# A change to a kernel

A Trainium2 kernel in raw Bass for eight cores. Each change is traced through the code before it is run; then its result is given, and at the end why.

## The reference

~~~python
import jax, jax.numpy as jnp
from jax import lax
import numpy as np
D_MODEL = 2048
BATCH = 8
SEQ = 2048
DEPTH = 4
CHUNK = 64
QBLK = 128
EPS = 1e-6
A_HEADS = 8
A_NOPE = 128
A_ROPE = 64
A_VDIM = 128
A_QLORA = 512
A_KVLORA = 256
ROPE_THETA = 10000.0
B_HEADS = 8
B_HDIM = 128
B_PREV = 8
B_BAND = (B_PREV + 1) * CHUNK
REL_CLIP = 128
SG_WIDTH = D_MODEL
SG_GROUPS = 8
SG_LEN = 128
A_WIDTH = A_HEADS * A_VDIM
B_WIDTH = B_HEADS * B_HDIM
AB_WIDTH = A_WIDTH + B_WIDTH
AB_IN = A_QLORA + A_KVLORA + A_ROPE + 3 * B_WIDTH + AB_WIDTH
N_EVEN = (DEPTH + 1) // 2
N_ODD = DEPTH // 2
kernel_name = "hybrid_mla_bandattn_gmlp_sandwich_adaln"
def rmsnorm(x, g):
    xf = x.astype(jnp.float32)
    y = xf * lax.rsqrt(jnp.mean(xf * xf, axis=-1, keepdims=True) + EPS)
    return y.astype(x.dtype) * g
def layernorm(x, g, b):
    xf = x.astype(jnp.float32)
    mu = jnp.mean(xf, axis=-1, keepdims=True)
    var = jnp.mean(jnp.square(xf - mu), axis=-1, keepdims=True)
    return ((xf - mu) * lax.rsqrt(var + EPS)).astype(x.dtype) * g + b
def rope(x, pos):
    half = x.shape[-1] // 2
    freqs = ROPE_THETA ** (-jnp.arange(half, dtype=jnp.float32) / half)
    ang = pos[:, None] * freqs[None, :]
    cos = jnp.cos(ang)[:, None, :].astype(x.dtype)
    sin = jnp.sin(ang)[:, None, :].astype(x.dtype)
    x1, x2 = x[..., :half], x[..., half:]
    return jnp.concatenate([x1 * cos - x2 * sin, x1 * sin + x2 * cos], axis=-1)
def chunk_causal_attention(q, k, v):
    bsz, s_len, h, dk = q.shape
    nb = s_len // QBLK
    scale = dk ** -0.5
    qb = q.reshape(bsz, nb, QBLK, h, dk).swapaxes(0, 1)
    kchunk = jnp.arange(s_len) // CHUNK
    def one(args):
        qi, i = args
        s = jnp.einsum('bqhd,bkhd->bhqk', qi, k, preferred_element_type=jnp.float32) * scale
        qchunk = (i * QBLK + jnp.arange(QBLK)) // CHUNK
        mask = kchunk[None, :] <= qchunk[:, None]
        p = jax.nn.softmax(jnp.where(mask, s, -jnp.inf), axis=-1)
        return jnp.einsum('bhqk,bkhd->bqhd', p.astype(v.dtype), v)
    o = lax.map(one, (qb, jnp.arange(nb)))
    return o.swapaxes(0, 1).reshape(bsz, s_len, h, v.shape[-1])
def chunk_band_attention(q, k, v, rel_table):
    bsz, s_len, h, d = q.shape
    nc = s_len // CHUNK
    scale = d ** -0.5
    pad = ((0, 0), (B_PREV * CHUNK, 0), (0, 0), (0, 0))
    kp = jnp.pad(k, pad)
    vp = jnp.pad(v, pad)
    rel = (B_PREV * CHUNK + jnp.arange(CHUNK))[:, None] - jnp.arange(B_BAND)[None, :]
    bias = rel_table[:, jnp.clip(rel, -REL_CLIP, REL_CLIP) + REL_CLIP].astype(jnp.float32)
    def one(i):
        qi = lax.dynamic_slice_in_dim(q, i * CHUNK, CHUNK, axis=1)
        kb = lax.dynamic_slice_in_dim(kp, i * CHUNK, B_BAND, axis=1)
        vb = lax.dynamic_slice_in_dim(vp, i * CHUNK, B_BAND, axis=1)
        s = jnp.einsum('bqhd,bkhd->bhqk', qi, kb, preferred_element_type=jnp.float32) * scale + bias[None]
        valid = (i - B_PREV) * CHUNK + jnp.arange(B_BAND) >= 0
        p = jax.nn.softmax(jnp.where(valid[None, None, None, :], s, -jnp.inf), axis=-1)
        return jnp.einsum('bhqk,bkhd->bqhd', p.astype(vb.dtype), vb)
    o = lax.map(one, jnp.arange(nc))
    return o.swapaxes(0, 1).reshape(bsz, s_len, h, d)
def mla_band_mixer(h, w_in, g_q, w_uq, g_kv, w_ukv, rel_table, w_out, pos):
    bsz, s_len, _ = h.shape
    z = h @ w_in
    o1 = A_QLORA
    o2 = o1 + A_KVLORA
    o3 = o2 + A_ROPE
    o4 = o3 + B_WIDTH
    o5 = o4 + B_WIDTH
    o6 = o5 + B_WIDTH
    cq, ckv, kr, bq, bk, bv, gate = jnp.split(z, [o1, o2, o3, o4, o5, o6], axis=-1)
    q = (rmsnorm(cq, g_q) @ w_uq).reshape(bsz, s_len, A_HEADS, A_NOPE + A_ROPE)
    q = jnp.concatenate([q[..., :A_NOPE], rope(q[..., A_NOPE:], pos)], axis=-1)
    kv = (rmsnorm(ckv, g_kv) @ w_ukv).reshape(bsz, s_len, A_HEADS, A_NOPE + A_VDIM)
    kr = rope(kr[:, :, None, :], pos)
    k = jnp.concatenate([kv[..., :A_NOPE], jnp.broadcast_to(kr, (bsz, s_len, A_HEADS, A_ROPE))], axis=-1)
    oa = chunk_causal_attention(q, k, kv[..., A_NOPE:]).reshape(bsz, s_len, A_WIDTH)
    shp = (bsz, s_len, B_HEADS, B_HDIM)
    ob = chunk_band_attention(bq.reshape(shp), bk.reshape(shp), bv.reshape(shp), rel_table)
    ob = ob.reshape(bsz, s_len, B_WIDTH)
    y = jnp.concatenate([oa, ob], axis=-1) * jax.nn.silu(gate)
    return y @ w_out
def spatial_gating_mixer(h, w_in, ln_g, ln_b, w_s, b_s, w_out):
    bsz, s_len, _ = h.shape
    u, v, gate = jnp.split(h @ w_in, 3, axis=-1)
    v = layernorm(v, ln_g, ln_b)
    n = s_len // SG_LEN
    dg = SG_WIDTH // SG_GROUPS
    v = v.reshape(bsz, n, SG_LEN, SG_GROUPS, dg)
    cpos = jnp.arange(SG_LEN) // CHUNK
    mask = cpos[None, :] <= cpos[:, None]
    ws = jnp.where(mask[None], w_s, jnp.zeros((), w_s.dtype))
    sv = jnp.einsum('gij,bnjgd->bnigd', ws, v) + b_s.T[:, :, None]
    y = u * sv.reshape(bsz, s_len, SG_WIDTH) * jax.nn.silu(gate)
    return y @ w_out
def setup_inputs(seed: int = 0) -> dict:
    key = jax.random.key(seed)
    ks = jax.random.split(key, 20)
    f32 = jnp.float32
    nrm = lambda k, shp, s: jax.random.normal(k, shp, f32) * s
    return {
        "x": nrm(ks[0], (BATCH, SEQ, D_MODEL), 1.0),
        "c": nrm(ks[1], (BATCH, D_MODEL), 1.0),
        "w_mod": nrm(ks[2], (DEPTH, D_MODEL, 3 * D_MODEL), 0.5 * D_MODEL ** -0.5),
        "b_mod": nrm(ks[3], (DEPTH, 3 * D_MODEL), 0.01),
        "g_pre": 1.0 + nrm(ks[4], (DEPTH, D_MODEL), 0.05),
        "g_post": 1.0 + nrm(ks[5], (DEPTH, D_MODEL), 0.05),
        "ab_w_in": nrm(ks[6], (N_EVEN, D_MODEL, AB_IN), D_MODEL ** -0.5),
        "a_g_q": 1.0 + nrm(ks[7], (N_EVEN, A_QLORA), 0.05),
        "a_w_uq": nrm(ks[8], (N_EVEN, A_QLORA, A_HEADS * (A_NOPE + A_ROPE)), A_QLORA ** -0.5),
        "a_g_kv": 1.0 + nrm(ks[9], (N_EVEN, A_KVLORA), 0.05),
        "a_w_ukv": nrm(ks[10], (N_EVEN, A_KVLORA, A_HEADS * (A_NOPE + A_VDIM)), A_KVLORA ** -0.5),
        "b_rel_bias": nrm(ks[11], (N_EVEN, B_HEADS, 2 * REL_CLIP + 1), 0.5),
        "ab_w_out": nrm(ks[12], (N_EVEN, AB_WIDTH, D_MODEL), AB_WIDTH ** -0.5),
        "sg_w_in": nrm(ks[13], (N_ODD, D_MODEL, 3 * SG_WIDTH), D_MODEL ** -0.5),
        "sg_ln_g": 1.0 + nrm(ks[14], (N_ODD, SG_WIDTH), 0.05),
        "sg_ln_b": nrm(ks[15], (N_ODD, SG_WIDTH), 0.01),
        "sg_w_s": nrm(ks[16], (N_ODD, SG_GROUPS, SG_LEN, SG_LEN), 0.5 * SG_LEN ** -0.5),
        "sg_b_s": 1.0 + nrm(ks[17], (N_ODD, SG_GROUPS, SG_LEN), 0.05),
        "sg_w_out": nrm(ks[18], (N_ODD, SG_WIDTH, D_MODEL), SG_WIDTH ** -0.5),
    }
def reference(x, c, w_mod, b_mod, g_pre, g_post, ab_w_in, a_g_q, a_w_uq, a_g_kv, a_w_ukv,
              b_rel_bias, ab_w_out, sg_w_in, sg_ln_g, sg_ln_b, sg_w_s, sg_b_s, sg_w_out):
    pos = jnp.arange(x.shape[1], dtype=jnp.float32)
    cs = jax.nn.silu(c)
    for l in range(DEPTH):
        mod = cs @ w_mod[l] + b_mod[l]
        shift, scale, gate = jnp.split(mod[:, None, :], 3, axis=-1)
        h = rmsnorm(x, g_pre[l]) * (1 + scale) + shift
        i = l // 2
        if l % 2 == 0:
            y = mla_band_mixer(h, ab_w_in[i], a_g_q[i], a_w_uq[i], a_g_kv[i], a_w_ukv[i],
                               b_rel_bias[i], ab_w_out[i], pos)
        else:
            y = spatial_gating_mixer(h, sg_w_in[i], sg_ln_g[i], sg_ln_b[i], sg_w_s[i],
                                     sg_b_s[i], sg_w_out[i])
        x = x + gate * rmsnorm(y, g_post[l])
    return x
~~~

## The kernel

This version passes the check below. Parts that the changes do not touch are left out, as marked.

~~~python
import numpy as np
from contextlib import ExitStack
import concourse.bass as bass
import concourse.mybir as mybir
from concourse.bass_utils import run_bass_kernel_spmd
F32 = mybir.dt.float32
BF16 = mybir.dt.bfloat16
AF = mybir.ActivationFunctionType
ALU = mybir.AluOpType
AX = mybir.AxisListType
S = 2048
D = 2048
DEPTH = 4
EPS = 1e-6
NEG = -30000.0
CE = ("pe", "act", "dve", "pool")
class Tok:
    __slots__ = ("name", "w", "r", "closed", "pr", "psum", "at", "hold")
    ALL = []
    def __init__(self, name, psum=False):
        self.name = name
        self.psum = psum
        self.reset()
        Tok.ALL.append(self)
    def reset(self):
        self.w = {}
        self.r = {}
        self.pr = {}
        self.closed = False
        self.at = 0
        self.hold = 0
# ... lines 32 to 35 left out
class Prog:
# ... lines 37 to 76 left out
    def op(self, eng, fn, r=(), w=(), wp=(), sig=True, dma=False, wl=False):
# ... lines 78 to 111 left out
        for t in wp:
            _merge(waits, t.r)
            if not t.closed:
                _merge(waits, t.pr)
        if eng == "pe":
            waits.pop("pe", None)
        elif xs:
# ... lines 119 to 130 left out
            else:
                waits.pop(eng, None)
# ... lines 133 to 142 left out
        else:
            pr, pw, pwp = self.pend[eng]
# ... lines 145 to 159 left out
        self.stream[eng].append((waits, fn, inc))
        if self.hook is not None and not wl and not self.pend["pe"][0]:
            self.hook()
    def emit(self, eng, e):
        seen = {}
        for waits, fn, inc in self.stream[eng]:
# ... lines 166 to 170 left out
            if fn is not None:
                ins = fn(e)
                if inc is not None:
# ... lines 174 to 176 left out
def build(depth=DEPTH, stop=None):
    Tok.ALL = []
    nc = bass.Bass("TRN2", target_bir_lowering=False)
    def din(name, shape, dt=F32):
        return nc.dram_tensor(name, list(shape), dt, kind="ExternalInput").ap()
    def dscr(name, shape, dt):
        return nc.dram_tensor(name, list(shape), dt).ap()
    x_in = din("x", [S, D])
    ccol = din("ccol", [128, 16])
    w_mod = din("w_mod", [4, D, 6144])
    b_mod = din("b_mod", [4, 6144])
# ... lines 188 to 196 stand in the diff
    crep = din("crep", [128, 16])
    ab_w_out = din("ab_w_out", [2, D, D])
    sg_w_in = din("sg_w_in", [2, D, 6144])
    lng_col = din("lng_col", [128, 32])
    lnb_col = din("lnb_col", [128, 32])
    sg_w_s = din("sg_w_s", [2, 8, 128, 128])
# ... lines 203 to 209 stand in the diff
    QN = dscr("QN", [8, 128, S], BF16)
    QR = dscr("QR", [4, 128, S], BF16)
    KN = dscr("KN", [8, 128, S], BF16)
    VA = dscr("VA", [S, 1024], BF16)
    BQ = dscr("BQ", [8, 128, S], BF16)
    BK = dscr("BK", [8, 128, S], BF16)
    BV = dscr("BV", [S, 1024], BF16)
    GT = dscr("GT", [S, D], BF16)
    UG = dscr("UG", [16, 128, S], BF16)
    VR = dscr("VR", [S, D], F32)
    es = ExitStack()
    with es:
        def sb(name, shape, dt):
            return es.enter_context(nc.sbuf_tensor(name, list(shape), dt))
        A = sb("A", [128, 16 * 2048], BF16)
        A3 = A[:].rearrange("p (k t) -> p k t", t=2048)
        AR = sb("AR", [128, 142 * 512], BF16)
        WB = [AR[:, 8192 * i:8192 * (i + 1)] for i in range(4)]
        SL = [AR[:, 32768 + 4096 * i:32768 + 4096 * (i + 1)] for i in range(8)]
        HB = [AR[:, 65536 + 2048 * i:65536 + 2048 * (i + 1)] for i in range(2)]
        row = AR[0:1, 69632:70656].bitcast(F32)
        brow = AR[0:1, 70656:71680].bitcast(F32)
        grow = AR[0:1, 71680:72704].bitcast(F32)
        PS = es.enter_context(nc.psum_tensor("PS", [128, 4096], F32))
        identb = sb("identb", [128, 128], BF16)
        onesb = sb("onesb", [128, 128], BF16)
# ... lines 236 to 248 stand in the diff
        H_t = [Tok("H%d" % i) for i in range(16)]
        HB_t = [Tok("HB%d" % i) for i in range(2)]
        PS_t = [Tok("PS%d" % i, psum=True) for i in range(8)]
        c_t = Tok("consts")
        st_t = [Tok("st%d" % i) for i in range(5)]
        row_t = Tok("row")
        brow_t = Tok("brow")
        grow_t = Tok("grow")
        M_t = [Tok("M%d" % i) for i in range(12)]
        X_t = {id(XS[0]): [Tok("XA%d" % i) for i in range(16)], id(XS[1]): [Tok("XB%d" % i) for i in range(16)],
               id(out): [Tok("out%d" % i) for i in range(16)], id(x_in): [Tok("xin%d" % i) for i in range(16)]}
        QN_t = [Tok("QN%d" % i) for i in range(8)]
        QR_t = [Tok("QR%d" % i) for i in range(4)]
        KN_t = [Tok("KN%d" % i) for i in range(8)]
        VA_t = Tok("VA")
# ... lines 264 to 269 left out
        def H(i):
            return SL[i // 2][:, (i % 2) * 2048:(i % 2) * 2048 + 2048]
        def H32(i):
            return H(i).bitcast(F32)
        def Fs(j):
            return SL[j].bitcast(F32)
        def F_t(j):
            return [H_t[2 * j], H_t[2 * j + 1]]
        def bank(b):
            return PS[:, b * 512:(b + 1) * 512]
        def Ag(k, g):
            return A_t[k][4 * g:4 * g + 4]
        def mm(o, lhsT, rhs, start, stop, r, w, sig):
            P.op("pe", lambda e: e.matmul(o, lhsT, rhs, start=start, stop=stop), r=r, w=w, sig=sig)
        def act(o, i, func, r, w=(), wp=(), bias=None, scale=None, accum=None):
            kw = {}
            if bias is not None:
                kw["bias"] = bias
            if scale is not None:
                kw["scale"] = scale
            if accum is not None:
                kw["accum_out"] = accum
            P.op("act", lambda e: e.activation(out=o, in_=i, func=func, **kw), r=r, w=w, wp=wp)
        def ts(eng, o, i, s1, s2, op0, op1, r, w=(), wp=()):
            if s2 is None:
                P.op(eng, lambda e: e.tensor_scalar(o, i, s1, None, op0), r=r, w=w, wp=wp)
            else:
                P.op(eng, lambda e: e.tensor_scalar(o, i, s1, s2, op0, op1), r=r, w=w, wp=wp)
        def stt(eng, o, i0, sc, i1, op0, op1, r, w=(), wp=()):
            P.op(eng, lambda e: e.scalar_tensor_tensor(o, i0, sc, i1, op0, op1), r=r, w=w, wp=wp)
        def tt(eng, o, i0, i1, op, r, w=(), wp=()):
            P.op(eng, lambda e: e.tensor_tensor(o, i0, i1, op), r=r, w=w, wp=wp)
        def cp(eng, o, i, r, w=(), wp=()):
            P.op(eng, lambda e: e.tensor_copy(o, i), r=r, w=w, wp=wp)
        def recip(o, i, r, w=(), wp=()):
            P.op("dve", lambda e: e.reciprocal(o, i), r=r, w=w, wp=wp)
        def mset(eng, o, val, w=(), wp=()):
            P.op(eng, lambda e: e.memset(o, val), w=w, wp=wp)
        def dma(q, o, i, r=(), w=(), wp=(), slow=False):
            if slow:
                P.op(q, lambda e: e.dma_start(out=o, in_=i, allow_slow_non_contiguous=True), r=r, w=w, wp=wp, dma=True)
            else:
                P.op(q, lambda e: e.dma_start(out=o, in_=i), r=r, w=w, wp=wp, dma=True)
        def chk(name):
            if stop == name:
                raise _Stop()
        rr = {"bank": 0, "fm": 0, "w": 0, "st": 0, "b6": 0, "mod": 0}
        def nb():
            b = rr["bank"] % 8
            rr["bank"] += 1
            return b
        def nfm():
            b = 4 * (rr["fm"] % 2)
            rr["fm"] += 1
            return b
        plan = {"bufs": [], "fns": [], "ready": [], "k": 0, "issued": 0}
        WBUF = {"W%d" % i: (WB[i], [WB_t[i]]) for i in range(4)}
# ... lines 327 to 344 left out
        def ring():
            rr["w"] += 1
            return "W%d" % ((rr["w"] - 1) % 4)
        def wload(src, nkc, ncols, bufcols=None, col_off=0, buf=None):
            bufcols = bufcols or ncols
            buf = buf or ring()
            ap, toks = WBUF[buf]
            view = ap[:, 0:nkc * bufcols].rearrange("p (k c) -> p k c", c=bufcols)
            def issue():
                P.op("pool", lambda e: e.dma_start(out=view[:, :, col_off:col_off + ncols], in_=src.rearrange("(k p) c -> p k c", p=128)),
                     w=toks, dma=True, wl=True)
            wload_generic(buf, issue)
            return view, toks
        def consts():
            dma("pool", identb[:], ident_d[:, :], w=[c_t])
# ... lines 360 to 371 stand in the diff
                return
            l, cg = mod_seq[n]
            c0 = (cg % 4) * 512
            dma("sp", brow, b_mod[l:l + 1, cg * 512:(cg + 1) * 512], w=[brow_t])
            if cg // 4 == 1:
                dma("sp", grow, g_pre[l:l + 1, c0:c0 + 512], w=[grow_t])
            elif cg // 4 == 2:
                dma("sp", grow, g_post[l:l + 1, c0:c0 + 512], w=[grow_t])
        def mod_group(l, cg, b=None):
# ... lines 381 to 385 left out
            wv, wt = wload(w_mod[l, :, cg * 512:(cg + 1) * 512], 16, 512)
# ... lines 387 to 400 left out
        tail = []
# ... lines 402 to 409 left out
        def tick():
            keep = []
            for n, fn in tail:
                if n <= 1:
                    fn()
                else:
                    keep.append((n - 1, fn))
            tail[:] = keep
        def b6():
            rr["b6"] += 1
            return (rr["b6"] - 1) % 6
# ... lines 421 to 426 left out
        def norm_stages(l_out, l_next, Xprev, Xnext):
            AR_, BR_ = 6, 7
            cols = {}
# ... lines 430 to 435 left out
            def newst(t_):
                si = rr["st"] % 5
                rr["st"] += 1
                cols[t_] = (si, si * 12)
# ... lines 440 to 448 left out
            def s2(t_):
                si, c = cols[t_]
                s_ = [st_t[si]]
                y, x = Fs(ys(t_)), Fs(xs(t_))
                h, ht = HB[t_ % 2], HB_t[t_ % 2]
                act(h, x, AF.Square, r=F_t(xs(t_)), w=s_ + [ht], accum=st[:, c + 7:c + 8])
                act(st[:, c + 8:c + 9], st[:, c + 7:c + 8], AF.Sqrt, r=s_, w=s_, bias=EPS, scale=1.0 / D)
                recip(st[:, c + 9:c + 10], st[:, c + 8:c + 9], r=s_, w=s_)
                stt("dve", y, x, st[:, c + 9:c + 10], Fs(AR_), ALU.mult, ALU.mult, r=F_t(xs(t_)) + F_t(AR_) + s_, w=F_t(ys(t_)))
                tt("pool", h, y, Fs(BR_), ALU.add, r=F_t(ys(t_)) + F_t(BR_), w=[ht])
                ht.hold += 1
            def s3(t_):
                h, ht = HB[t_ % 2], HB_t[t_ % 2]
                ht.hold -= 1
                for q in range(2):
                    b = 6 + q
                    tp = bank(b).bitcast(BF16)
                    for j in range(8):
                        fc = 8 * q + j
                        o, i_ = tp[:, j * 128:(j + 1) * 128], h[:, fc * 128:(fc + 1) * 128]
                        P.op("pe", lambda e, o=o, i_=i_: e.transpose(o, i_, identb[:]), r=[ht, c_t], w=[PS_t[b]], sig=(j == 7))
                    dst = A3[:, 8 * q:8 * q + 8, t_ * 128:(t_ + 1) * 128]
                    src = tp.rearrange("p (c t) -> p c t", t=128)
                    act(dst, src, AF.Copy, r=[PS_t[b]], w=[A_t[8 * q + j][t_] for j in range(8)])
            def hold2(t_):
                return F_t(xs(t_)) + F_t(ys(t_)) + F_t(AR_) + F_t(BR_)
            return load, newst, s1, s2, s3, cols, hold2
        def norm0():
            rep_load(6, 1)
            rep_load(7, 0)
# ... lines 479 to 492 stand in the diff
            for cg in range(4):
                ws.append(wload(w_out_l[:, cg * 512:(cg + 1) * 512], 16, 512, buf=bufs[cg]))
            rep_load(0, l * 3 + 2)
            load(0)
            def more():
                load(1)
                if make_h:
                    rep_load(6, l * 3 + 4)
                    rep_load(7, l * 3 + 3)
            if not tail:
# ... lines 503 to 508 left out
            for u, (t_, cg) in enumerate(units):
                wv, wt = ws[cg]
# ... lines 511 to 520 left out
                act(bank(b), bank(b), AF.Square, r=[PS_t[b]], w=[st_t[si]] if cg == 0 else [], wp=[] if cg == 0 else [st_t[si]],
                    accum=st[:, c + cg:c + cg + 1])
# ... lines 523 to 538 left out
        def fm_unit(wv, wt, cols, nkc, rhs_fn, b, tg, M=128):
# ... lines 540 to 543 left out
        def fm_block(wv, wt, cols, nkc, rhs_fn, b0, M=128, banks=None):
# ... lines 545 to 549 left out
        def rhs_A(kc, tg):
            return A3[:, kc, tg * 512:(tg + 1) * 512], Ag(kc, tg)
        def tm_tile(t_, rhs_fn, nkc, lhs_fn):
            b = nb()
            for kc in range(nkc):
                lhsT, lt = lhs_fn(kc, t_)
                rhs, rt = rhs_fn(kc)
                mm(bank(b), lhsT, rhs, kc == 0, kc == nkc - 1, r=lt + rt, w=[PS_t[b]], sig=(kc == nkc - 1))
            return b
        def lhs_A(kc, t_):
            return A3[:, kc, t_ * 128:(t_ + 1) * 128], [A_t[kc][t_]]
        ev = {"i": 0}
        def evac_copy(o, i_, r, w=(), wp=()):
            ev["i"] += 1
            if ev["i"] % 2 == 0:
# ... lines 565 to 638 stand in the diff
                b0 = nfm()
                fm_block(wkv, wkt, slice(h * 256, h * 256 + 128), 2, rhs_ckv, b0)
                hi = eh[ek % 4]
                ek += 1
                for tg in range(4):
# ... lines 644 to 698 stand in the diff
                return H(12 + k // 4)[:, 512 * (k % 4):512 * (k % 4) + 512 * n], PTA_t[k:k + n]
            def slab(c0):
                if len(mods) > 12:
                    mods.pop(0)()
                return wload(w_in[:, c0:c0 + 512], 16, 512)
            def fm_cols(c0, dst, dst_t):
                for blk in range(8):
                    if blk % 4 == 0:
                        wv_, wt_ = slab(c0 + blk * 128)
                    b0 = nfm()
                    fm_block(wv_, wt_, slice((blk % 4) * 128, (blk % 4) * 128 + 128), 16, rhs_A, b0)
                    o, ot = stage(4 * (blk % 2), 4)
                    for tg in range(4):
                        evac_copy(o[:, tg * 512:(tg + 1) * 512], bank(b0 + tg), r=[PS_t[b0 + tg]], w=[ot[tg]])
                    dma("sp", dst[blk], o, r=ot, w=[dst_t[blk]])
            def tm_cols(c0, fn, dst, dst_t):
                wv_, wt_ = slab(c0)
                for t_ in range(16):
                    b = tm_tile(t_, lambda kc: (wv_[:, kc, :], wt_), 16, lhs_A)
                    o, ot = stage(t_ % 8, 1)
                    fn(o, bank(b), r=[PS_t[b]], w=ot)
                    dma("sp", dst[t_ * 128:(t_ + 1) * 128, :], o, r=ot, wp=[dst_t])
# ... lines 721 to 723 left out
            for cg in range(2):
                tm_cols(2880 + cg * 512, evac_copy, BV[:, cg * 512:(cg + 1) * 512], BV_t)
            early(1)
            for cg in (0, 2, 1, 3):
                tm_cols(3904 + cg * 512, lambda o, i_, r, w: act(o, i_, AF.Silu, r=r, w=w), GT[:, cg * 512:(cg + 1) * 512], GT_t[cg])
                if cg == 2:
                    early(2)
            while len(mods) > 12:
                mods.pop(0)()
# ... lines 733 to 739 stand in the diff
                ch.w = dict(parent.w)
                ch.r = dict(parent.r)
                ch.pr = dict(parent.pr)
                ch.closed = parent.closed
        def tok_join(parent, children):
            w, r, pr = {}, {}, {}
            for ch in children:
                _merge(w, ch.w)
                _merge(r, ch.r)
                _merge(r, ch.w)
                _merge(pr, ch.pr)
            parent.w, parent.r, parent.pr, parent.closed = w, r, pr, True
        SS_t = [Tok("SS%d" % k) for k in range(16)]
        KV_t = [Tok("KV%d" % k) for k in range(8)]
# ... lines 754 to 781 left out
        def attn(i, KRz):
# ... lines 783 to 816 left out
            TP = [H(14)[:, k * 256:(k + 1) * 256] for k in range(4)]
            bt = [H32(15)[:, k * 256:(k + 1) * 256] for k in range(2)]
            scl = {"a": 192.0 ** -0.5, "b": 128.0 ** -0.5}
            def kv(kind, n):
                k = 2 * (n % 2) + (kind == "b")
                lo, mid, hi = kvr[k]
# ... lines 823 to 868 left out
            def run(mods):
# ... lines 870 to 900 left out
                def s_stage(x):
# ... lines 902 to 905 left out
                    kind, n, G, first, last, tl, masks, bias = it
# ... lines 907 to 946 left out
                def pv_stage(x):
# ... lines 948 to 950 left out
                    kind, n, G, first, last, tl, masks, bias = it
# ... lines 952 to 963 left out
                def evict(x, kind, n, G, ob):
# ... lines 965 to 978 left out
                    def trans():
                        tb_ = take_o()
                        tp = bank(tb_).bitcast(BF16)
                        for q in range(2):
                            o, i_ = tp[:, q * 128:(q + 1) * 128], TP[ti][:, q * 128:(q + 1) * 128]
# ... lines 984 to 1014 left out
        def odd_layer(i):
            w_in = sg_w_in[i]
# ... lines 1017 to 1056 left out
            for cg in range(4):
                wu, wut = wload(w_in[:, cg * 512:(cg + 1) * 512], 16, 512, buf=Wn(2 * (cg % 2)))
                wg, wgt = wload(w_in[:, 4096 + cg * 512:4096 + (cg + 1) * 512], 16, 512, buf=Wn(2 * (cg % 2) + 1))
                for cb in range(4):
                    fc = cg * 4 + cb
                    cs_ = slice(cb * 128, (cb + 1) * 128)
# ... lines 1063 to 1133 left out
            for t_ in range(16):
                c = (t_ % 4) * 32
                s_ = [BN_t[t_ % 4]]
                for cg in range(4):
                    u += 1
                    wv, wt = vs[cg]
# ... lines 1140 to 1146 left out
                    if cg == 3:
# ... lines 1148 to 1152 left out
                        for k_ in range(4):
                            act(vn[:, k_ * 512:(k_ + 1) * 512], bank(held[k_]), AF.Identity, r=[PS_t[held[k_]]] + s_, wp=[H_t[14 + t_ % 2]],
                                bias=bn[:, c + 28:c + 29], scale=bn[:, c + 27:c + 28])
                        for q in range(4):
                            tasks.setdefault(u + 1 + q, []).append(later([H_t[10], H_t[12 + t_ % 2], H_t[14 + t_ % 2]] + F_t(4), lambda t_=t_, q=q: spatial(t_, q)))
                    for fn in tasks.pop(u, []):
                        fn()
            for u_ in sorted(tasks):
                for fn in tasks[u_]:
                    tail.append((u_ - u, fn))
            tail.append((max(tasks) - u, lambda: (tok_join(H_t[11], TM_t), tok_join(row_t, BN_t + [LN_t]))))
            return [Wn(2), Wn(3), Wn(0), Wn(1)]
        TM_t = [Tok("TM%d" % k) for k in range(2)]
        LN_t = Tok("LN")
        def whole():
            consts()
            chk("const")
# ... lines 1170 to 1177 stand in the diff
                if l == 0:
                    mods = [(lambda b=None, cg=cg: mod_group(0, cg, b)) for cg in range(8, 12)]
                    mods += [(lambda b=None, l1=l1, cg=cg: mod_group(l1, cg, b)) for l1 in (1, 2) for cg in range(12)]
                elif l == 2:
# ... lines 1182 to 1188 stand in the diff
                    w_out_l = ab_w_out[i]
                else:
                    bufs = odd_layer(i)
                    w_out_l = sg_w_out[i]
                chk("mix%d" % l)
                Xnext = out if l + 1 == depth else XS[(l + 1) % 2]
                out_norm(l, w_out_l, Xcur, Xnext, l + 1 < depth, bufs)
                chk("out%d" % l)
                Xcur = Xnext
            tail_flush()
        def reset_all():
            P.reset()
            for t in Tok.ALL:
# ... lines 1202 to 1216 left out
        fin = {}
# ... lines 1218 to 1238 left out
def _host_inputs(inputs, b):
# ... lines 1240 to 1243 left out
        return np.ascontiguousarray(np.asarray(v, dtype=f).reshape(-1, 128).T)
    def cols(m):
        return np.ascontiguousarray(np.concatenate([col(m[l]) for l in range(m.shape[0])], axis=1))
    tab = np.asarray(inputs["b_rel_bias"], dtype=f)
    kk = np.arange(64)[:, None]
    cc = np.arange(320)[None, :]
    idx = np.minimum(cc - kk + 128, 256)
    TB = tab[:, :, idx]
    tb4 = np.full((2, 8, 128, 256), NEG, dtype=f)
    tb4[:, :, 0:64, :] = TB[:, :, :, 0:256]
    tb4[:, :, 64:128, 64:256] = TB[:, :, :, 0:192]
    tb3 = np.empty((2, 8, 128, 128), dtype=f)
    tb3[:, :, 0:64, :] = TB[:, :, :, 128:256]
    tb3[:, :, 64:128, :] = TB[:, :, :, 64:192]
    crep = np.ascontiguousarray(np.broadcast_to(tab[:, :, 256].reshape(1, 16), (128, 16)), dtype=f)
# ... lines 1259 to 1271 stand in the diff
        "ident": np.eye(128, dtype=f), "ropecs": cs,
    }
    return {k: np.ascontiguousarray(np.asarray(v, dtype=f)) for k, v in d.items()}
_NC = {}
def kernel(**inputs):
    inputs = {k: np.asarray(v) for k, v in inputs.items()}
    if DEPTH not in _NC:
        _NC[DEPTH] = build(DEPTH)
# ... lines 1280 to 1282 left out
    for b in range(8):
        m = _host_inputs(inputs, b) if shared is None else dict(shared)
        if shared is None:
# ... lines 1286 to 1292 left out
~~~

## The check

Each version is built for the chip and then run in the instruction-level simulator with its race detector on. The run must end, and the outputs must be finite and agree with the reference within bounds. A version can fail by a data race, a semaphore race, a deadlock, NaN or inf, wrong values, a read of memory that it has not written, or a refusal by the build. The simulator fills memory that was never written with NaN and refuses most reads of bytes that still belong to an earlier tile.

## Change 1, to the kernel above

~~~diff
--- before.py
+++ after.py
@@ -188,9 +188,9 @@
     g_pre = din("g_pre", [4, D])
     g_post = din("g_post", [4, D])
     ab_w_in = din("ab_w_in", [2, D, 5952])
-    gq_col = din("gq_col", [128, 8])
+    a_g_q = din("a_g_q", [2, 512])
     a_w_uq = din("a_w_uq", [2, 512, 1536])
-    gkv_col = din("gkv_col", [128, 4])
+    a_g_kv = din("a_g_kv", [2, 256])
     a_w_ukv = din("a_w_ukv", [2, 256, 2048])
     tb4 = din("tb4", [2, 8, 128, 256])
     tb3 = din("tb3", [2, 8, 128, 128])
@@ -203,7 +203,7 @@
     sg_b_s = din("sg_b_s", [2, 1024])
     sg_w_out = din("sg_w_out", [2, D, D])
     ident_d = din("ident", [128, 128])
-    ropecs = din("ropecs", [128, S])
+    ropecs = din("ropecs", [128, 1024])
     out = nc.dram_tensor("out", [S, D], F32, kind="ExternalOutput").ap()
     XS = [dscr("XA", [S, D], F32), dscr("XB", [S, D], F32)]
     MROW = dscr("MROW", [12, D], F32)
@@ -236,13 +236,10 @@
         onesf = sb("onesf", [128, 128], F32)
         csT = sb("csT", [128, 16], BF16)
         ccol_t = AR[:, 71680:71712].bitcast(F32)
-        gq_t = sb("gq_t", [128, 8], F32)
-        gkv_t = sb("gkv_t", [128, 4], F32)
         crep_t = sb("crep_t", [128, 16], F32)
         lng_t = AR[:, 69632 + 256:69632 + 288].bitcast(F32)
         lnb_t = AR[:, 69632 + 288:69632 + 320].bitcast(F32)
         st = sb("st", [128, 60], F32)
-        fold3 = sb("fold3", [128, 192], BF16)
         P = Prog(nc, es)
         A_t = [[Tok("A%d_%d" % (k, t)) for t in range(16)] for k in range(16)]
         WB_t = [Tok("WB%d" % i) for i in range(4)]
@@ -360,12 +357,8 @@
             mset("dve", onesb[:], 1.0, wp=[c_t])
             mset("dve", onesf[:], 1.0, wp=[c_t])
             dma("sp", ccol_t, ccol[:, :], w=[grow_t])
-            dma("sp", gq_t[:], gq_col[:, :], wp=[c_t])
-            dma("sp", gkv_t[:], gkv_col[:, :], wp=[c_t])
             dma("sp", crep_t[:], crep[:, :], wp=[c_t])
             act(csT[:], ccol_t, AF.Silu, r=[grow_t], wp=[c_t])
-            mset("dve", fold3[:], 0.0, w=[c_t])
-            tt("dve", fold3[:, 64:128], identb[:, 0:64], identb[:, 64:128], ALU.add, r=[c_t], w=[c_t])
         mod_seq = [(0, cg) for cg in (4, 5, 6, 7, 0, 1, 2, 3, 8, 9, 10, 11)] + [(l, cg) for l in (1, 2, 3) for cg in range(12)]
         def mod_pre(n):
             if n >= len(mod_seq):
@@ -479,14 +472,15 @@
             load, newst, s1, s2, s3, cols, hold2 = norm_stages(None, 0, x_in, None)
             load(0)
             load(1)
-            for t_ in range(16):
-                newst(t_)
-                s2(t_)
+            def step(t_):
+                if 2 <= t_ <= 17:
+                    s3(t_ - 2)
+                if t_ < 16:
+                    newst(t_)
+                    s2(t_)
                 if t_ + 2 < 16:
                     load(t_ + 2)
-                if t_ >= 1:
-                    s3(t_ - 1)
-            tail.append((0, lambda: s3(15)))
+            return step
         def out_norm(l, w_out_l, Xprev, Xnext, make_h, bufs):
             load, newst, s1, s2, s3, cols, hold2 = norm_stages(l, l + 1, Xprev, Xnext)
             ws = []
@@ -565,74 +559,103 @@
                 act(o, i_, AF.Copy, r=r, w=w, wp=wp)
             else:
                 cp("dve", o, i_, r=r, w=w, wp=wp)
-        def even_layer(i, mods):
+        LRN_t = [Tok("LR%d" % k) for k in range(6)]
+        RT_t = [Tok("RT%d" % i) for i in range(4)]
+        def rope_tm(src, srct, ngr, t_, ta, tb, dst, rtok, wtok):
+            cs_ = H32(0)[:, t_ * 64:t_ * 64 + 64]
+            c_b = cs_[:, 0:32].unsqueeze(1).to_broadcast([128, 2 * ngr, 32])
+            s_b = cs_[:, 32:64].unsqueeze(1).to_broadcast([128, 2 * ngr, 32])
+            v3 = src.rearrange("p (g c) -> p g c", c=32)
+            tt("dve", ta.rearrange("p (g c) -> p g c", c=32), v3, c_b, ALU.mult, r=srct + [H_t[0]], w=[rtok])
+            tt("dve", tb.rearrange("p (g c) -> p g c", c=32), v3, s_b, ALU.mult, r=srct + [H_t[0]], wp=[rtok])
+            ta4, tb4_, d4 = [z.rearrange("p (g h c) -> p g h c", h=2, c=32) for z in (ta, tb, dst)]
+            tt("dve", d4[:, :, 0, :], ta4[:, :, 0, :], tb4_[:, :, 1, :], ALU.subtract, r=[rtok], w=[wtok])
+            tt("dve", d4[:, :, 1, :], ta4[:, :, 1, :], tb4_[:, :, 0, :], ALU.add, r=[rtok], wp=[wtok])
+        def even_layer(i, mods, pre):
             w_in = ab_w_in[i]
-            CS = Fs(4)
-            dma("sp", CS, ropecs[:, :], w=F_t(4))
-            cqn = [H(0), H(1), H(2), H(3)]
-            ckvn = [H(4), H(5)]
-            sq_h = [H32(6), H32(7)]
-            rst_h = H32(11)
-            Tt = H(11)[:, 1024:1536]
+            tok_split(H_t[1], LRN_t[0:3])
+            dma("sp", H32(0), ropecs[:, :], w=[H_t[0]])
+            gq_r, gkv_r = H32(1)[:, 0:512], H32(1)[:, 512:768]
+            ta_s, tb_s = H32(1)[:, 768:832], H32(1)[:, 832:896]
+            dma("sp", gq_r, a_g_q[i:i + 1, :].broadcast_to([128, 512]), w=[LRN_t[0]])
+            dma("sp", gkv_r, a_g_kv[i:i + 1, :].broadcast_to([128, 256]), wp=[LRN_t[0]])
+            tok_split(row_t, LRN_t[3:6])
+            rw = AR[:, 69632:70656]
+            cq_s, ckv_s, KT = rw[:, 0:512], rw[:, 512:768], rw[:, 768:960]
+            mset("dve", KT, 0.0, w=[LRN_t[5]])
+            wv, wt = wload(w_in[:, 0:512], 16, 512)
+            wv1, wt1 = wload(w_in[:, 512:832], 16, 320)
+            bc_, bd_ = ring(), ring()
+            cq_ap, cq_tk = WBUF[bc_]
+            ck_ap, ck_tk = WBUF[bd_]
+            cqn = [cq_ap[:, 2048 * k:2048 * k + 2048] for k in range(4)]
+            ckvn = [ck_ap[:, 2048 * k:2048 * k + 2048] for k in range(2)]
             KRz = [(H(10), H_t[10]), (HB[1], HB_t[1])]
-            foldA, foldB = fold3[:, 64:192], fold3[:, 0:128]
-            def kr_fold(src_bank, tg):
-                tt("dve", Tt, bank(src_bank), CS[:, tg * 512:(tg + 1) * 512], ALU.mult, r=[PS_t[src_bank]] + F_t(4), w=[H_t[11]])
-                for fold, (dst, dst_tok) in zip((foldA, foldB), KRz):
-                    bf = nb()
-                    mm(bank(bf), fold, Tt, True, True, r=[H_t[11], c_t], w=[PS_t[bf]], sig=True)
-                    evac_copy(dst[:, tg * 512:(tg + 1) * 512], bank(bf), r=[PS_t[bf]], wp=[dst_tok])
-            def lowrank_group(wv, wt, ncb, g_t, gcol0, outs, with_kr):
-                for tg in range(4):
-                    for cb in range(ncb):
-                        for kc in range(16):
-                            mm(bank(cb), wv[:, kc, cb * 128:(cb + 1) * 128], A3[:, kc, tg * 512:(tg + 1) * 512],
-                               kc == 0, kc == 15, r=wt + Ag(kc, tg), w=[PS_t[cb]], sig=(kc == 15))
-                        tick()
-                    if with_kr:
-                        for kc in range(16):
-                            mm(bank(2), wv[:, kc, 256:384], A3[:, kc, tg * 512:(tg + 1) * 512],
-                               kc == 0, kc == 15, r=wt + Ag(kc, tg), w=[PS_t[2]], sig=(kc == 15))
-                    sbk = 4 + (tg % 2)
-                    for cb in range(ncb):
-                        sq = sq_h[cb % 2][:, (cb // 2 % 2) * 512:(cb // 2 % 2) * 512 + 512]
-                        sq_tok = H_t[6 + cb % 2]
-                        act(sq, bank(cb), AF.Square, r=[PS_t[cb]], w=[sq_tok])
-                        mm(bank(sbk), onesf[:], sq, cb == 0, cb == ncb - 1, r=[sq_tok, c_t], w=[PS_t[sbk]], sig=True)
-                    rst = rst_h[:, 0:512]
-                    act(rst, bank(sbk), AF.Sqrt, r=[PS_t[sbk]], w=[H_t[11]], bias=EPS, scale=1.0 / (ncb * 128))
-                    recip(rst, rst, r=[H_t[11]], w=[H_t[11]])
-                    for cb in range(ncb):
-                        o, ot = outs[cb]
-                        stt("dve", o[:, tg * 512:(tg + 1) * 512], bank(cb), g_t[:, gcol0 + cb:gcol0 + cb + 1], rst, ALU.mult, ALU.mult,
-                            r=[PS_t[cb], H_t[11], c_t], wp=[ot])
-                    if with_kr:
-                        kr_fold(2, tg)
-            wv, wt = wload(w_in[:, 0:512], 16, 512)
-            wv1, wt1 = wload(w_in[:, 512:832], 16, 320, bufcols=384)
-            lowrank_group(wv, wt, 4, gq_t, i * 4, [(cqn[k], H_t[k]) for k in range(4)], False)
-            chk("g0")
-            ts("dve", wv1[:, :, 320:352], wv1[:, :, 288:320], -1.0, None, ALU.mult, None, r=wt1, wp=wt1)
-            cp("dve", wv1[:, :, 352:384], wv1[:, :, 256:288], r=wt1, wp=wt1)
-            lowrank_group(wv1, wt1, 2, gkv_t, i * 2, [(ckvn[k], H_t[4 + k]) for k in range(2)], True)
+            lr = {"n": 0}
+            def lr_stats(t_, bc, bk):
+                lr["n"] += 1
+                sc = H32(1)[:, 896 + 8 * (t_ % 2):904 + 8 * (t_ % 2)]
+                tk = [LRN_t[1 + t_ % 2]]
+                act(cq_s, bank(bc), AF.Square, r=[PS_t[bc]], w=[LRN_t[3]] + tk, scale=512.0 ** -0.5, accum=sc[:, 0:1])
+                act(ckv_s, bank(bk)[:, 0:256], AF.Square, r=[PS_t[bk]], w=[LRN_t[4]], wp=tk, scale=256.0 ** -0.5, accum=sc[:, 1:2])
+                act(sc[:, 2:4], sc[:, 0:2], AF.Sqrt, r=tk, w=tk, bias=EPS, scale=1.0)
+                recip(sc[:, 4:6], sc[:, 2:4], r=tk, w=tk)
+                stt("dve", cq_s, bank(bc), sc[:, 4:5], gq_r, ALU.mult, ALU.mult, r=[PS_t[bc], LRN_t[0]] + tk, w=[LRN_t[3]])
+                stt("dve", ckv_s, bank(bk)[:, 0:256], sc[:, 5:6], gkv_r, ALU.mult, ALU.mult, r=[PS_t[bk], LRN_t[0]] + tk, w=[LRN_t[4]])
+                rope_tm(bank(bk)[:, 256:320], [PS_t[bk]], 1, t_, ta_s, tb_s, KT[:, 64:128], RT_t[0], LRN_t[5])
+            def lr_trans(t_):
+                b = 6 + t_ % 2
+                tp = bank(b).bitcast(BF16)
+                srcs = [(cq_s[:, 128 * k:128 * k + 128], LRN_t[3]) for k in range(4)]
+                srcs += [(ckv_s[:, 128 * k:128 * k + 128], LRN_t[4]) for k in range(2)]
+                srcs += [(KT[:, 64:192], LRN_t[5]), (KT[:, 0:128], LRN_t[5])]
+                for j, (i_, tk) in enumerate(srcs):
+                    o = tp[:, j * 128:(j + 1) * 128]
+                    P.op("pe", lambda e, o=o, i_=i_: e.transpose(o, i_, identb[:]), r=[tk, c_t], w=[PS_t[b]], sig=(j == 7))
+                ts_ = slice(t_ * 128, (t_ + 1) * 128)
+                act(cq_ap.rearrange("p (k t) -> p k t", t=2048)[:, :, ts_], tp[:, 0:512].rearrange("p (k t) -> p k t", t=128), AF.Copy,
+                    r=[PS_t[b]], wp=cq_tk)
+                act(ck_ap.rearrange("p (k t) -> p k t", t=2048)[:, :, ts_], tp[:, 512:1024].rearrange("p (k t) -> p k t", t=128), AF.Copy,
+                    r=[PS_t[b]], wp=ck_tk)
+            if pre is not None:
+                pre(0)
+                pre(1)
+                pre(2)
+            for t_ in range(16):
+                if pre is not None:
+                    pre(t_ + 3)
+                bc = b6()
+                for kc in range(16):
+                    mm(bank(bc), A3[:, kc, t_ * 128:(t_ + 1) * 128], wv[:, kc, :], kc == 0, kc == 15,
+                       r=[A_t[kc][t_]] + wt, w=[PS_t[bc]], sig=(kc == 15))
+                tick()
+                if t_ > 0:
+                    lr_trans(t_ - 1)
+                bk = b6()
+                for kc in range(16):
+                    mm(bank(bk)[:, 0:320], A3[:, kc, t_ * 128:(t_ + 1) * 128], wv1[:, kc, :], kc == 0, kc == 15,
+                       r=[A_t[kc][t_]] + wt1, w=[PS_t[bk]], sig=(kc == 15))
+                tick()
+                lr_stats(t_, bc, bk)
+            lr_trans(15)
             chk("g1")
+            for k in range(2):
+                dma("sp", KRz[k][0], ck_ap[:, 4096 + 2048 * k:6144 + 2048 * k], r=ck_tk, w=[KRz[k][1]])
+            tok_join(H_t[1], LRN_t[0:3])
+            tok_join(row_t, LRN_t[3:6])
             if len(mods) > 12:
                 mods.pop(0)()
             wkv, wkt = wload(a_w_ukv[i], 2, 2048)
             wkv4 = wkv.rearrange("p k (h c) -> p k h c", c=256)
             bq_ = ring()
-            wq4 = WBUF[bq_][0].rearrange("p (k h c) -> p k h c", k=4, c=256)
+            wq4 = WBUF[bq_][0][:, 0:6144].rearrange("p (k h c) -> p k h c", k=4, c=192)
             wqt = WBUF[bq_][1]
             def wq_issue():
-                for kc in range(4):
-                    o, i_ = wq4[:, kc, :, 0:192], a_w_uq[i, kc * 128:(kc + 1) * 128, :].rearrange("p (h c) -> p h c", c=192)
-                    P.op("pool", lambda e, o=o, i_=i_: e.dma_start(out=o, in_=i_),
-                         w=wqt if kc == 0 else [], wp=[] if kc == 0 else wqt, dma=True, wl=True)
+                P.op("pool", lambda e: e.dma_start(out=WBUF[bq_][0][:, 0:6144].rearrange("p (k c) -> p k c", c=1536), in_=a_w_uq[i].rearrange("(k p) c -> p k c", p=128)),
+                     w=wqt, dma=True, wl=True)
             wload_generic(bq_, wq_issue)
-            ts("dve", wq4[:, :, :, 192:224], wq4[:, :, :, 160:192], -1.0, None, ALU.mult, None, r=wqt, wp=wqt)
-            cp("dve", wq4[:, :, :, 224:256], wq4[:, :, :, 128:160], r=wqt, wp=wqt)
             def rhs_ckv(kc, tg):
-                return ckvn[kc][:, tg * 512:(tg + 1) * 512], [H_t[4 + kc]]
+                return ckvn[kc][:, tg * 512:(tg + 1) * 512], ck_tk
             eh = [12, 13, 14, 15]
             ek = 0
             for h in range(8):
@@ -644,55 +667,54 @@
                     evac_copy(H(hi)[:, tg * 512:(tg + 1) * 512], bank(b0 + tg), r=[PS_t[b0 + tg]], wp=[H_t[hi]])
                 dma("sp", KN[h], H(hi), r=[H_t[hi]], w=[KN_t[h]])
             for t_ in range(16):
+                hi = eh[ek % 4]
+                ek += 1
                 for half in range(2):
                     b = tm_tile(t_, lambda kc: (wkv4[:, kc, 4 * half:4 * half + 4, 128:256], wkt), 2,
-                                lambda kc, t2: (ckvn[kc][:, t2 * 128:(t2 + 1) * 128], [H_t[4 + kc]]))
-                    hi = eh[ek % 4]
-                    ek += 1
-                    o = H(hi)[:, 0:512]
-                    evac_copy(o, bank(b), r=[PS_t[b]], w=[H_t[hi]])
-                    dma("sp", VA[t_ * 128:(t_ + 1) * 128, half * 512:(half + 1) * 512], o, r=[H_t[hi]], wp=[VA_t])
+                                lambda kc, t2: (ckvn[kc][:, t2 * 128:(t2 + 1) * 128], ck_tk))
+                    evac_copy(H(hi)[:, half * 512:half * 512 + 512], bank(b), r=[PS_t[b]], wp=[H_t[hi]])
+                dma("sp", VA[t_ * 128:(t_ + 1) * 128, :], H(hi)[:, 0:1024], r=[H_t[hi]], wp=[VA_t])
             chk("kv")
-            tok_split(H_t[11], RT_t)
-            pend_fold = []
-            def fold_go():
-                pr, tg, tp, o, ot, fin = pend_fold.pop(0)
-                bf = nb()
-                T0, T1 = [H(11)[:, (2 * tp + k) * 512:(2 * tp + k + 1) * 512] for k in range(2)]
-                mm(bank(bf), foldA, T0, True, False, r=[RT_t[2 * tp], c_t], w=[PS_t[bf]], sig=False)
-                mm(bank(bf), foldB, T1, False, True, r=[RT_t[2 * tp + 1], c_t], w=[PS_t[bf]], sig=True)
-                evac_copy(o[:, tg * 512:(tg + 1) * 512], bank(bf), r=[PS_t[bf]], wp=[ot])
-                if fin:
-                    dma("sp", QR[pr], o, r=[ot], w=[QR_t[pr]])
+            tok_split(H_t[3], RT_t[2:4])
+            qr_p = []
+            def qr_trans():
+                t_ = qr_p.pop(0)
+                QT = H(3)[:, 512 * (t_ % 2):512 * (t_ % 2) + 512]
+                b = nb()
+                tp = bank(b).bitcast(BF16)
+                for j in range(4):
+                    o, i_ = tp[:, j * 128:(j + 1) * 128], QT[:, j * 128:(j + 1) * 128]
+                    P.op("pe", lambda e, o=o, i_=i_: e.transpose(o, i_, identb[:]), r=[RT_t[2 + t_ % 2], c_t], w=[PS_t[b]], sig=(j == 3))
+                hs = 4 + (t_ // 4) % 2
+                sv = H(hs).rearrange("p (j t) -> p j t", t=512)
+                act(sv[:, :, (t_ % 4) * 128:(t_ % 4) * 128 + 128], tp[:, 0:512].rearrange("p (j t) -> p j t", t=128), AF.Copy,
+                    r=[PS_t[b]], wp=[H_t[hs]])
+                if t_ % 4 == 3:
+                    tg = t_ // 4
+                    dma("sp", QR[:, :, tg * 512:(tg + 1) * 512].rearrange("j p t -> p j t"), sv, r=[H_t[hs]], wp=QR_t)
+            def qr_unit(t_):
+                b = nb()
+                for kc in range(4):
+                    mm(bank(b), cqn[kc][:, t_ * 128:(t_ + 1) * 128], wq4[:, kc, :, 128:192], kc == 0, kc == 3,
+                       r=wqt + cq_tk, w=[PS_t[b]], sig=(kc == 3))
+                rope_tm(bank(b), [PS_t[b]], 8, t_, H32(2)[:, 0:512], H32(2)[:, 512:1024], H(3)[:, 512 * (t_ % 2):512 * (t_ % 2) + 512],
+                        H_t[2], RT_t[2 + t_ % 2])
+                qr_p.append(t_)
             for h in range(8):
-                b0 = nfm()
-                for kc in range(4):
-                    for tg in range(4):
-                        mm(bank(b0 + tg), wq4[:, kc, h, 0:128], cqn[kc][:, tg * 512:(tg + 1) * 512], kc == 0, kc == 3,
-                           r=wqt + [H_t[kc]], w=[PS_t[b0 + tg]], sig=(kc == 3))
                 hi = eh[ek % 4]
                 ek += 1
                 for tg in range(4):
-                    evac_copy(H(hi)[:, tg * 512:(tg + 1) * 512], bank(b0 + tg), r=[PS_t[b0 + tg]], wp=[H_t[hi]])
+                    b = nb()
+                    for kc in range(4):
+                        mm(bank(b), wq4[:, kc, h, 0:128], cqn[kc][:, tg * 512:(tg + 1) * 512], kc == 0, kc == 3,
+                           r=wqt + cq_tk, w=[PS_t[b]], sig=(kc == 3))
+                    act(H(hi)[:, tg * 512:(tg + 1) * 512], bank(b), AF.Copy, r=[PS_t[b]], wp=[H_t[hi]])
+                    if tg % 2 == 0:
+                        qr_unit(2 * h + tg // 2)
+                    elif qr_p:
+                        qr_trans()
                 dma("sp", QN[h], H(hi), r=[H_t[hi]], w=[QN_t[h]])
-                if h % 2 == 0:
-                    continue
-                hi = eh[ek % 4]
-                ek += 1
-                for tg in range(4):
-                    tp = tg % 2
-                    for k in range(2):
-                        br = nb()
-                        for kc in range(4):
-                            mm(bank(br), wq4[:, kc, h - 1 + k, 128:256], cqn[kc][:, tg * 512:(tg + 1) * 512],
-                               kc == 0, kc == 3, r=wqt + [H_t[kc]], w=[PS_t[br]], sig=(kc == 3))
-                        tt("dve", H(11)[:, (2 * tp + k) * 512:(2 * tp + k + 1) * 512], bank(br), CS[:, tg * 512:(tg + 1) * 512], ALU.mult,
-                           r=[PS_t[br]] + F_t(4), w=[RT_t[2 * tp + k]])
-                    pend_fold.append((h // 2, tg, tp, H(hi), H_t[hi], tg == 3))
-                    if len(pend_fold) > 1:
-                        fold_go()
-                fold_go()
-            tok_join(H_t[11], RT_t)
+            tok_join(H_t[3], RT_t[2:4])
             chk("q")
             early, at_run = attn(i, KRz)
             def stage(k, n):
@@ -733,7 +755,6 @@
             chk("inproj")
             at_run(mods)
         bt_t = [Tok("bt%d" % i) for i in range(2)]
-        RT_t = [Tok("RT%d" % i) for i in range(4)]
         def tok_split(parent, children):
             assert not parent.hold
             for ch in children:
@@ -1170,8 +1191,7 @@
             for cg in (4, 5, 6, 7, 0, 1, 2, 3):
                 mod_group(0, cg)
             chk("mod")
-            norm0()
-            chk("norm0")
+            step0 = norm0()
             Xcur = x_in
             for l in range(depth):
                 mods = []
@@ -1182,7 +1202,7 @@
                     mods = [(lambda b=None, cg=cg: mod_group(3, cg, b)) for cg in range(12)]
                 i = l // 2
                 if l % 2 == 0:
-                    even_layer(i, mods)
+                    even_layer(i, mods, step0 if l == 0 else None)
                     while mods:
                         mods.pop(0)()
                     bufs = [ring() for _ in range(4)]
@@ -1259,13 +1279,14 @@
     half = 32
     freqs = (10000.0 ** (-np.arange(half, dtype=f) / f(half))).astype(f)
     ang = (np.arange(S, dtype=f)[None, :] * freqs[:, None]).astype(f)
-    cs = np.concatenate([np.cos(ang), np.cos(ang), np.sin(ang), np.sin(ang)], 0).astype(f)
+    cs = np.concatenate([np.cos(ang), np.sin(ang)], 0).astype(f)
+    cs = cs.reshape(64, 16, 128).transpose(2, 1, 0).reshape(128, 1024)
     d = {
         "x": x, "ccol": col(c),
         "w_mod": inputs["w_mod"], "b_mod": inputs["b_mod"],
         "g_pre": inputs["g_pre"], "g_post": inputs["g_post"],
-        "ab_w_in": inputs["ab_w_in"], "gq_col": cols(np.asarray(inputs["a_g_q"])), "a_w_uq": inputs["a_w_uq"],
-        "gkv_col": cols(np.asarray(inputs["a_g_kv"])), "a_w_ukv": inputs["a_w_ukv"],
+        "ab_w_in": inputs["ab_w_in"], "a_g_q": inputs["a_g_q"], "a_w_uq": inputs["a_w_uq"],
+        "a_g_kv": inputs["a_g_kv"], "a_w_ukv": inputs["a_w_ukv"],
         "tb4": tb4, "tb3": tb3, "crep": crep, "ab_w_out": inputs["ab_w_out"],
         "sg_w_in": inputs["sg_w_in"], "lng_col": cols(np.asarray(inputs["sg_ln_g"])), "lnb_col": cols(np.asarray(inputs["sg_ln_b"])),
         "sg_w_s": inputs["sg_w_s"], "sg_b_s": np.asarray(inputs["sg_b_s"], dtype=f).reshape(2, 1024), "sg_w_out": inputs["sg_w_out"],
~~~

### Trace

1. Hunks in diff order.
   - Inputs: `gq_col`/`gkv_col` become `a_g_q` [2,512] and `a_g_kv` [2,256], and `ropecs` becomes [128,1024].
   - SBUF: `gq_t`, `gkv_t`, `fold3` are removed.
   - `consts`: their loads and the fold build are removed.
   - `norm0`: returns `step` instead of running the 16 tiles. Touches HB, `st`, banks 6 and 7.
   - `even_layer`, low rank part: token-major. Touches H(0), H(1), the `row` area, ring buffers `bc_`/`bd_`, banks 0 to 7, KRz.
   - `wq4`: 192 columns per head, 6144 in all.
   - VA: one 1024-column store per tile.
   - Q part: rope through H(2), H(3), transposes, stores from H(4)/H(5).
   - `RT_t` moved up, `whole` passes `step0`, host tables rearranged.

2. Inputs and tables. The host dictionary now supplies `a_g_q` and `a_g_kv` under the declared names. `cs` is [64, 2048], reshaped to [64,16,128] and transposed to [128,16,64], so tile `t_` has cos at `64*t_` and sin at `64*t_+32`. `H32(0)` is 1024 fp32 wide, and `cs_[:, 0:32]`, `cs_[:, 32:64]` match. Closed.

3. SBUF areas. H32(1) holds 512 + 256 + 64 + 64 columns, then `896 + 8*(t_%2)` up to 912, under 1024. The row area is 1024 bf16: `cq_s` 0:512, `ckv_s` 512:768, `KT` 768:960. `cq_s` overlaps `lng_t`, at offset 256. Is a constant destroyed? In the passing code `row` already overlays partition 0 of that area, and `consts` as printed in the diff has no load of it. The odd layer joins `LN_t` into `row_t`, which suggests a load there. That load is in left-out lines, so this place decides nothing.

4. Rope arithmetic. `ta = src*cos` and `tb = src*sin` in groups of 32. `ta4[..0..] - tb4_[..1..]` gives x1·cos − x2·sin. `ta4[..1..] + tb4_[..0..]` gives x2·cos + x1·sin. Both match the reference. Each DVE instruction reads at most one PSUM tensor, which the Trainium skill's PSUM page allows. The second add only lists `r=[rtok]`, and both products were registered on `rtok`. Closed.

5. KR layout. `KT` is zero in 0:64 and 128:192, kr in 64:128. `KT[:, 64:192]` transposes to kr on rows 0 to 63 and zeros below; `KT[:, 0:128]` to zeros and then kr. These are the outputs of the old `foldA` and `foldB`. Eight blocks of 128 bf16 fill one 2 KiB bank. The last four go to `ck_ap` as k = 0..3, so columns 4096:8192 hold the two KR forms, and the two DMAs copy exactly those. Closed.

6. Statistics. Square with scale 512^-0.5 and accumulation gives the mean square; `ckv` uses 256^-0.5. Sqrt adds EPS, the reciprocal follows, and `sc[:,4:5]`, `sc[:,5:6]` are used as scales. In trip 0 `lr_stats(0)` writes; in trip 1 `lr_trans(0)` reads before `lr_stats(1)` overwrites, with tokens `LRN_t[3..5]` ordering them. The last tile is transposed after the loop. Closed.

7. `pre` schedule in layer 0. Steps 0, 1, 2 run first, and step 2 does `s3(0)`. Trip `t_` calls `pre(t_+3)`, which does `s3(t_+1)`, so tile `t_` of A is written before its matmul. Trip 14 calls `pre(17)`, doing `s3(15)`; trip 15 calls `pre(18)`, which does nothing. HB alternates: `s3(t-2)` precedes `s2(t)` on the same HB. Both `s3` and `lr_trans` use banks 6/7 with PS tokens, while `b6()` stays in 0..5. Closed, save that the `xs`/`ys` slot numbers are left out.

8. Ring lifetimes, the new long-lived use. `ring()` returns `"W%d" % ((rr["w"] - 1) % 4)`. With W_s the first buffer in layer 0, the calls run as follows:
   - `wload(w_in[:, 0:512], ...)` takes s.
   - `wload(w_in[:, 512:832], ...)` takes s+1.
   - `bc_, bd_ = ring(), ring()` take s+2 and s+3.
   - `if len(mods) > 12: mods.pop(0)()` comes next.
   - `wkv, wkt = wload(a_w_ukv[i], 2, 2048)`.
   - `bq_ = ring()`.
   
   Does the pop run? In `whole`, layer 0 builds 4 entries plus 24, so 28 > 12 and it does. It calls `mod_group`, whose printed line is `wload(w_mod[l, :, cg * 512:(cg + 1) * 512], 16, 512)` with no `buf`, so it takes a ring slot: s+4 ≡ s. Then `wkv` takes s+1, and `bq_` takes s+2, which is `bc_`.

9. Is `bc_` still live then? `cqn` is four 2048-column views of `cq_ap`, the buffer `bc_`. Its reads come in the later Q loop: `mm(bank(b), wq4[:, kc, h, 0:128], cqn[kc][...])` and `qr_unit` with `cqn[kc]` as the stationary operand. `wq_issue` writes `WBUF[bq_][0][:, 0:6144]` before them. So `cqn[0]`, `cqn[1]` and `cqn[2]` (columns 0 to 6143) are replaced by `w_uq` weights, and only `cqn[3]` (6144:8192) survives. Nothing between `lr_trans(15)` and the Q loop copies `cqn` elsewhere. The KR copies take only `ck_ap`.

10. Could the tokens prevent it? The load has `w=wqt`, the same token as `cq_tk`. The token makes the DMA wait for the Activation writes of `cqn`, and makes the later matmuls wait for the DMA. It orders the accesses without preserving the data, so the overwrite is not a race. The prefetch planner lines are left out; they decide when the load is issued, not which buffer `bq_` names. With the load in its written place, nothing restores `cqn` after it.

11. Layer 2 for comparison: `mods` has 12 entries, `len(mods) > 12` is false, `wkv` takes s and `bq_` takes s+1, so both `bc_` and `bd_` survive. The collision belongs to layer 0, where `ckvn` in s+3 is also intact through the KN and VA work.

12. Nature of the result. The buffer contents are finite, since weights and normalised activations are ordinary numbers. Layer 0 then forms QN and QR from `w_uq` times `w_uq` plus one right quarter. Three quarters of the contraction is wrong, with elements near 0.04 in place of near 1. The scores are far from the reference, the softmax stays finite, and `oa` is wrong for most rows. It feeds half of the input of `w_out`, and `rmsnorm` then scales the result to full size. No NaN source appears, as the matmuls read only written bytes.

13. Remaining places. VA now fills 1024 columns of H(hi) and stores them to 1024 columns of VA, with `ek` stepped once per tile; closed. `sv` is [128, 4, 512] and `QR[:, :, tg*512...]` has 4 × 512 columns per row p; head pair j lands on rows 0 to 127 in the order `QT` holds, two heads of 64. `tg` odd calls `qr_trans` once per `qr_unit`, so all 16 tiles are drained at h = 7, tg = 3. `QT` alternates by `t_ % 2` with tokens `RT_t[2]` and `RT_t[3]`. Closed. Removing `fold3` leaves no printed use of it.

14. Weighing. The one fault found is the ring collision of steps 8 and 9, met on every schedule in layer 0 because the buffer name is fixed by the call count. It is ordered by tokens, so no race or hang should come before it, and it leaves finite numbers. The remaining risk to this reading is in left-out lines of the planner and of `mod_group`. The forecast is finite outputs that disagree with the reference.

Verdict before the run: it gives wrong values (chance of passing: 5 in 100).

### Result

The version gave wrong values.

~~~text
output 0 (8, 2048, 2048): relative error 4.729e-02 (under 2e-2 is asked for); farthest at (5, 4, 1824): -1.9823179244995117 for -3.1040289402008057
~~~

## Trying a fix

Steps 8 and 9 found this fault: in layer 0 `bq_` names the buffer of `bc_`. Output 0's 4.729e-02 against 2e-2, and -1.98 for -3.10 at (5, 4, 1824), are their finite wrong values. The repair must keep the extra ring slot out of `cqn`'s lifetime.

~~~diff
--- before.py
+++ after.py
@@ -644,6 +644,4 @@
             tok_join(H_t[1], LRN_t[0:3])
             tok_join(row_t, LRN_t[3:6])
-            if len(mods) > 12:
-                mods.pop(0)()
             wkv, wkt = wload(a_w_ukv[i], 2, 2048)
             wkv4 = wkv.rearrange("p k (h c) -> p k h c", c=256)
@@ -717,4 +715,6 @@
             tok_join(H_t[3], RT_t[2:4])
             chk("q")
+            if len(mods) > 12:
+                mods.pop(0)()
             early, at_run = attn(i, KRz)
             def stage(k, n):
~~~

Without the pop, `wkv` takes s and `bq_` takes s+1, both dead by then, so `cqn` and `ckvn` survive in s+2 and s+3. The moved pop takes s+2 after the last read of `cqn`; the total of ring calls stays the same, and `row_t` is joined before it. The new risk is the planner's later issue of that load, in left-out lines, or a second numeric fault hidden by the first. Both seem small, because `slab` pops the same group shortly afterwards. Chance of passing: 89 in 100.

The patched version passed the check.

The run confirms that the patch cures the fault: `cqn` keeps its buffer until its last read. It was not run on a chip. The patch keeps change 1 and gives up only the early place of one `mod_group`. Popping before `tok_split(row_t, LRN_t[3:6])` and the two low rank loads would also keep `bq_` off `bc_` and `bd_`; that form was not run. The planner risk in the forecast was a guess at left-out lines. `slab` pops from the same list `mods`, but it takes the entries after the one that the moved pop has run.

## Why change 1 failed

The rule that decides the case comes from `return "W%d" % ((rr["w"] - 1) % 4)`: a buffer taken from the ring is sure of its contents only until the fourth later call takes the same name, whose user may then overwrite it. Shared tokens order that reuse but keep no data. Before the change the same pop was harmless, because `cqn = [H(0), H(1), H(2), H(3)]` lay outside the ring. A chip would be harmed too, because the buffer names are fixed when the program is built; not run.

The trace in hindsight. The forecast before the first run was right. Steps 8 and 9 decided it and hold: the `ring()` calls were counted, and the slot was tied to `cqn`, still read in the query loop. Recounted: 28 entries in layer 0 against 12 in layer 2, 6144 = 3 × 2048 overwritten columns, and 16 `qr_unit` calls drained by 16 `qr_trans` calls. Step 12's "wrong for most rows" was an estimate that no run shows row by row. The patched version keeps the rest of the change, which settles the doubts of step 3 on `lng_t` and step 7 on the left-out `xs`/`ys` slots for the simulator. Step 10 rested partly on left-out planner lines.

To carry over. When long-lived data moves into a rotating buffer ring, count every allocation up to its last read, conditional ones inside helpers included, for each layer: tokens order a reuse but do not preserve the contents.
